# A change to a kernel

A Trainium2 kernel in Tile. Each change is traced through the code before it is run; then its result is given, and at the end why.

## The inputs

From the reference program:

~~~python
D_MODEL = 1024
BATCH = 1
SEQ = 256
DEPTH = 2
DEC_BATCH = 1
DEC_SEQ = 1024
PAST_LEN = 256
GRID_W = 64
EPS = 1e-6
H_A = 8
Q_LORA = 256
KV_LORA = 128
NOPE = 64
ROPE = 32
V_A = 64
D_A = H_A * V_A
ROPE_FREQ = ROPE // 4
ROPE_THETA = 10000.0
Q_BLOCK = 128
H_B = 4
DK_B = 128
DV_B = 128
D_B = H_B * DV_B
CONV_K = 3
CHUNK = 64
D_MIX = D_A + D_B
IN_SIZES = (Q_LORA, KV_LORA, ROPE, D_A, H_B * DK_B, H_B * DK_B, H_B * DV_B, D_B, 2 * H_B, 2 * H_B)
IN_DIM = Q_LORA + KV_LORA + ROPE + D_A + 2 * H_B * DK_B + H_B * DV_B + D_B + 4 * H_B
kernel_name = "hybrid_mla_gdn_diffusion_step"
F32 = jnp.float32
_drawn_inputs = setup_inputs
def setup_inputs(seed: int = 0) -> dict:
    key = jax.random.key(seed)
    ks = jax.random.split(key, 24)
    nrm = lambda k, shape, s: jax.random.normal(k, shape, F32) * s
    dt = jnp.exp(jax.random.uniform(ks[20], (DEPTH, 2, H_B), F32, np.log(1e-3), np.log(1e-1)))
    return {
        "x_prompt": nrm(ks[0], (BATCH, SEQ, D_MODEL), 1.0),
        "x_sample": nrm(ks[1], (DEC_BATCH, DEC_SEQ, D_MODEL), 1.0),
        "cache_ckv": nrm(ks[2], (DEC_BATCH, DEPTH, PAST_LEN, KV_LORA), 1.0),
        "cache_kpe": nrm(ks[3], (DEC_BATCH, DEPTH, PAST_LEN, ROPE), 1.0),
        "state_gdn": nrm(ks[4], (DEC_BATCH, DEPTH, 2, H_B, DK_B, DV_B), 0.1),
        "c": nrm(ks[5], (DEC_BATCH, D_MODEL), 1.0),
        "c_ctx": nrm(ks[6], (D_MODEL,), 1.0),
        "norm_w": 1.0 + nrm(ks[7], (DEPTH, D_MODEL), 0.02),
        "w_ada": nrm(ks[8], (DEPTH, D_MODEL, 3 * D_MODEL), D_MODEL ** -0.5),
        "b_ada": nrm(ks[9], (DEPTH, 3 * D_MODEL), 0.02),
        "w_in": nrm(ks[10], (DEPTH, D_MODEL, IN_DIM), D_MODEL ** -0.5),
        "q_a_norm": 1.0 + nrm(ks[11], (DEPTH, Q_LORA), 0.02),
        "w_qb": nrm(ks[12], (DEPTH, Q_LORA, H_A * (NOPE + ROPE)), Q_LORA ** -0.5),
        "kv_a_norm": 1.0 + nrm(ks[13], (DEPTH, KV_LORA), 0.02),
        "w_kvb": nrm(ks[14], (DEPTH, KV_LORA, H_A * (NOPE + V_A)), KV_LORA ** -0.5),
        "conv_w": nrm(ks[15], (DEPTH, CONV_K, 3 * H_B * DK_B), CONV_K ** -0.5),
        "a_log": jnp.log(jax.random.uniform(ks[16], (DEPTH, 2, H_B), F32, 1.0, 16.0)),
        "dt_bias": dt + jnp.log(-jnp.expm1(-dt)),
        "o_norm": 1.0 + nrm(ks[17], (DEPTH, DV_B), 0.02),
        "w_out": nrm(ks[18], (DEPTH, D_MIX, D_MODEL), D_MIX ** -0.5),
        "final_norm": 1.0 + nrm(ks[19], (D_MODEL,), 0.02),
    }
def setup_inputs(seed=0):
    import zlib
    import numpy as np
    out = dict(_drawn_inputs(seed))
    spreads = {}
    factors = {'cache_ckv': 4.987,
     'cache_kpe': 8.0,
     'q_a_norm': 8.0,
     'o_norm': 6.249,
     'final_norm': 2.829}
    for name, (base, spread) in spreads.items():
        noise = np.random.default_rng([zlib.crc32(name.encode()), seed]).standard_normal(out[name].shape)
        drawn = base * np.exp(spread * noise) if base else spread * noise
        out[name] = __import__('jax').numpy.asarray(drawn.astype(out[name].dtype))
    for name, factor in factors.items():
        out[name] = (out[name] * factor).astype(out[name].dtype)
    return out
~~~

## The kernel

This version passes the check below. Parts that the changes do not touch are left out, as marked.

~~~python
from collections import deque
from contextlib import ExitStack, contextmanager
import numpy as np
import concourse.bass as bass
from concourse import mybir
F32 = mybir.dt.float32
F32R = mybir.dt.float32r
AF = mybir.ActivationFunctionType
ALU = mybir.AluOpType
AX = mybir.AxisListType
PSUM = bass.MemoryType.PSUM
DRAM = bass.MemoryType.DRAM
P = 128
DM = 1024
KD = DM // P
SEQ = 256
NS = 1024
T = SEQ + NS
NT = T // P
PAST = 256
NK = T + PAST
DEPTH = 2
HA = 8
HB = 4
GW = 64
EPS = 1e-6
SCALE = 96.0 ** -0.5
BLK = ((0, 256), (256, 512), (768, 512))
TP = T + 2
NEG = -1e30
XB = 6
WB = 8
TAIL = 6
ORDER = 'misc k0 q0 v0 l0 l1 gb0 lk ga0 k1 q1 v1 k2 q2 v2 k3 q3 v3 gb1 gb2 gb3 ga1 ga2 ga3'
PR = dict(ada=2.2, w=2.5, e=2.4, load=2.3, s=1, g=2, p=2.1, kp=2.2, q2=2.2, lat=1, oa=2.45, rope=2.44, prep0=3, prep=3, vv=3, main=4, fin=2, ex=4, red=3, red0=3, prec=5, ldc=4.5, mm=5, fc=1)
VADD = (3, 7, 11)
VLAST = 1
VWO = 0
PMB = 2
PACE = (0, 0, 0, 1, 2, 3, 4, 4, 5, 6, 7)
def coff(c):
    return c * P + (2 if c >= 2 else 0)
class Thread:
    def __init__(self, prio, gen, t):
        self.prio, self.gen, self.t = prio, gen, t
        self.q, self.wait = deque(), None
class Sched:
    CODE = {"PE": 0, "S": 1, "V": 2, "G": 3, "D": 4}
    LAT = (
# ... lines 50 to 55 left out
    WINDOW, IDLE = 3413, 1000
    clk, wr, rd, pred, hist, pending = {}, {}, {}, {}, {}, {}
    banks = []
    active = None
    bw = 0.0
    spin = None
    busy = deque()
    seq = 0
    half = False
    psum = set()
    def __init__(self):
        self.th = []
        self.flags = set()
        self.t = 0.0
    def add(self, prio, gen):
        Sched.push(lambda: self.th.append(Thread(prio, gen, self.t)))
    def flag(self, name):
        Sched.push(lambda: self.flags.add(name))
    @staticmethod
    def push(f):
        if Sched.active is None:
            f()
        else:
            Sched.active.q.append(f)
    def run(self):
        while self.th:
            best = None
            for t in self.th:
                if t.q:
                    op = t.q[0]
                    if not isinstance(op, Op):
                        r = 0.0
                    elif op.blocker():
                        continue
                    else:
                        r = op.start()
                elif t.wait is None or t.wait in self.flags:
                    r = t.t
                elif t.wait == "bank" and Sched.banks:
                    r = max(t.t, min(Sched.banks))
                else:
                    continue
                if best is None or (r, t.prio) < best[:2]:
                    best = (r, t.prio, t)
            assert best, [(t.gen, t.wait) for t in self.th]
            r, _, t = best
            if t.q:
                if isinstance(t.q[0], Op):
                    self.t = t.t = max(t.t, r)
                Sched.step(t)
                while t.q and isinstance(t.q[0], Op) and t.q[0].half and not t.q[0].blocker():
                    Sched.step(t)
                continue
# ... lines 109 to 116 left out
            self.th = [x for x in self.th if x.q or x.wait != "end"]
            if t.wait == "end" and t.q:
                t.gen, t.wait = iter(()), None
    @contextmanager
    def side(self, prio):
        th, old = Thread(prio, iter(()), self.t), Sched.active
        self.th.append(th)
        Sched.active = th
        yield
        Sched.active = old
    @staticmethod
    def force(op):
        while op in op.thread.q:
            b = op.thread.q[0]
            b = b.blocker() if isinstance(b, Op) else None
            if b:
                Sched.force(b)
            else:
                Sched.step(op.thread)
    @staticmethod
    def step(t):
        op = t.q.popleft()
        if isinstance(op, Op):
            op.emit()
        else:
            op()
    @staticmethod
    def keep_warm(s):
        c = Sched.clk.get("PE", 0.0)
        while Sched.busy and Sched.busy[0][1] < s - Sched.WINDOW:
            Sched.busy.popleft()
        gap = s - c
        idle = max(0, c - max(s - Sched.WINDOW, 0)) - sum(b - max(a, s - Sched.WINDOW) for a, b in Sched.busy)
        n = int((gap - max(150, Sched.IDLE - idle)) / 214)
        for _ in range(n):
            Sched.spin()
        if n > 0:
            Sched.busy.append((c, c + 214 * n))
    @staticmethod
    def after(x, eng):
        return (x >> 3) + Sched.LAT[x & 7][eng] if x else 0
    @staticmethod
    def span(x):
        sh = [int(q) for q in x.tensor.shape]
        n = int(np.prod(sh))
        dram = x.space == DRAM
        row = n if dram else n // sh[0]
        g = 1 if x.space == PSUM else min(max(row // 64, 1), 64)
        if x.space == PSUM:
            Sched.psum.add(x.name)
        if x.name not in Sched.wr:
            Sched.wr[x.name], Sched.rd[x.name] = [0] * (4 * g + 1), [0] * (4 * g + 1)
        ap = [(int(a), int(b)) for a, b in x.ap]
        lo = int(x.offset) % row
        hi = min(lo + sum(a * (b - 1) for a, b in (ap if dram else ap[1:])), row - 1)
        if x.space == PSUM:
            lo, hi = 0, row - 1
        p0 = 0 if dram else int(x.start_partition())
        q0, q1 = (0, 0) if dram else (p0 // 32, (p0 + int(x.shape[0]) - 1) // 32)
        return x.name, [(q * g + lo * g // row, q * g + hi * g // row + 1) for q in range(q0, q1 + 1)]
class Op:
    def __init__(self, call, eng, ns, outs, ins):
        self.call, self.eng, self.ns = call, eng, ns
        self.outs, self.ins = [Sched.span(x) for x in outs], [Sched.span(x) for x in ins]
        self.thread = Sched.active
        self.half = outs[0].start_partition() if eng == "PE" and int(outs[0].shape[0]) <= 64 else None
        self.names = {n for n, _ in self.outs}
        Sched.seq += 1
        self.seq = Sched.seq
        for n, _ in self.outs + self.ins:
            Sched.pending.setdefault(n, []).append(self)
    def blocker(self):
        for n, _ in self.outs:
            for y in Sched.pending[n]:
                if y.seq < self.seq and y.thread is not self.thread:
                    return y
        for n, _ in self.ins:
            for y in Sched.pending[n]:
                if y.seq < self.seq and y.thread is not self.thread and n in y.names:
                    return y
    def start(self):
        s, g = Sched.clk.get(self.eng, 0.0), self.eng
        for n, sp in self.ins:
            for a, b in sp:
                s = max(s, Sched.after(max(Sched.wr[n][a:b]), g))
            if n in Sched.psum:
                x = max(Sched.rd[n])
                if x & 7 != Sched.CODE[g]:
                    s = max(s, Sched.after(x, g))
        for n, sp in self.outs:
            for a, b in sp:
                for x in (Sched.rd, Sched.wr) if g not in ("PE", "D") else (Sched.rd,):
                    x = max(x[n][a:b])
                    if x & 7 != Sched.CODE[g]:
                        s = max(s, Sched.after(x, g))
            p = Sched.pred.get(n)
            if isinstance(p, str):
                s = max(s, Sched.after(max(Sched.wr[p]), g), Sched.after(max(Sched.rd[p]), g))
            elif p is not None:
                s = max(s, p)
        return s
    def emit(self):
        s = self.start()
        if self.eng == "PE":
            if self.half:
                self.ns = 20
            elif Sched.half and self.half is None:
                s += 85
            Sched.half = self.half is not None
        e = s + self.ns
        if self.eng == "PE":
            Sched.keep_warm(s)
            Sched.busy.append((s, e))
        if self.eng == "D":
            e = Sched.bw = max(s + 1100, Sched.bw) + self.ns
        Sched.clk[self.eng] = s + 450 if self.eng == "D" else e
        e = int(e) * 8 + Sched.CODE[self.eng]
        for n, sp in self.ins:
            r = Sched.rd[n]
            for a, b in sp:
                r[a:b] = [max(q, e) for q in r[a:b]]
        for n, sp in self.outs:
            w = Sched.wr[n]
            for a, b in sp:
                w[a:b] = [max(q, e) for q in w[a:b]]
            Sched.pred.pop(n, None)
        for n, _ in self.outs + self.ins:
            Sched.pending[n].remove(self)
        self.call()
class Eng:
    def __init__(self, eng, key):
        self.eng, self.key = eng, key
    def __getattr__(self, name):
        f = getattr(self.eng, name)
        def g(*a, **k):
            aps = [x for x in list(a[1:]) + list(k.values()) if hasattr(x, "start_partition")]
            acc = k.get("accum_out")
            outs = [a[0]] if acc is None else [a[0], acc]
            op = Op(lambda: f(*a, **k), self.key, self.ns(name, a, k, aps), outs, [x for x in aps if x is not acc])
            if Sched.active is None:
                op.emit()
            else:
                Sched.active.q.append(op)
        return g
    def ns(self, name, a, k, aps):
        size = lambda t: int(np.prod(t.shape[1:]))
        n = size(a[0])
        if self.key == "D":
            return int(np.prod(a[0].shape)) * 4 / 360
        if self.key == "PE":
            if name == "transpose":
                return 109
            if n == 1:
                return 214
            f = 0.4219 * (1 if a[2].dtype == F32R else 4)
            return f * max(n, min(int(a[1].shape[1]), 128))
        if name == "tensor_reduce":
            n = size(a[1])
        ptr = sum(size(x) == 1 for x in aps)
        if self.key == "S":
            return 51 + 0.8333 * n + 93 * ptr + 42 * (aps[0].space != PSUM)
        if self.key == "G":
            if k.get("op") == ALU.pow:
                return 300 + 165 * n
            if name == "memset":
                return 40 + 0.86 * n
            return 300 + 3 * n if name == "tensor_scalar" else 150 + 2.105 * n
        fast = name in ("tensor_copy", "tensor_scalar", "memset") and all(x.space != PSUM for x in aps)
        return 67 + n * (0.53 if fast else 6.3 if name == "reciprocal" else 1.045) + 61 * ptr
class Pool:
    def __init__(self, pool, bufs):
        self.pool, self.bufs, self.t0 = pool, bufs, Sched.clk.get("PE", 0.0)
    def tile(self, shape, dtype, tag=None, name=None, bufs=None):
        k = dict(name=name)
        p = self.t0
        if tag is not None:
            k["tag"] = tag
            h = Sched.hist.setdefault((id(self), tag), [])
            b = bufs or self.bufs
            if len(h) >= b:
                p = h[-b]
                while Sched.pending.get(p):
                    Sched.force(Sched.pending[p][0])
        if bufs is not None:
            k["bufs"] = bufs
        t = self.pool.tile(shape, dtype, **k)
        Sched.span(t)
        Sched.pred[t.name] = p
        if tag is not None:
            h.append(t.name)
        return t
def body(tc, I, O):
    nc = tc.nc
    ctx = ExitStack()
    ctx.enter_context(tc.manual_schedule())
    for d in (Sched.clk, Sched.wr, Sched.rd, Sched.pred, Sched.hist, Sched.pending):
        d.clear()
    Sched.banks, Sched.active, Sched.bw = [0.0] * 7, None, 0.0
    Sched.busy.clear()
    def open_pool(stack, name, bufs=1, **k):
        return Pool(stack.enter_context(tc.tile_pool(name=name, bufs=bufs, **k)), bufs)
    PE, V, S, G, SY = Eng(nc.tensor, "PE"), Eng(nc.vector, "V"), Eng(nc.scalar, "S"), Eng(nc.gpsimd, "G"), Eng(nc.sync, "D")
    GD = Eng(nc.gpsimd, "D")
    cp = open_pool(ctx, "cp")
    dp = open_pool(ctx, "dp", space=DRAM)
    pp = open_pool(ctx, "pp", bufs=7, space=PSUM)
    sp = open_pool(ctx, "sp", space=PSUM)
    def bank(name):
        yield "bank"
        Sched.banks.remove(min(Sched.banks))
        t = pp.pool.tile([P, 512], F32, tag="mm", name=name)
        Sched.span(t)
        return t
    def free(t):
        Sched.push(lambda: Sched.banks.append(Sched.after(max(Sched.wr[t.name] + Sched.rd[t.name]), "PE")))
    def const(name, shape):
        t = cp.tile(shape, F32, name=name)
        SY.dma_start(t, I[name])
        return t
    cvec = const("cvec", [P, 2, KD])
    ident = const("ident", [P, P])
    vecs = const("vecs", [P, DEPTH, 12])
    spare = sp.pool.tile([P, P], F32, name="spare")
    Sched.spin = lambda: nc.tensor.matmul(spare, ident, ident, start=True, stop=True)
    twos = cp.tile([P, 64], F32, name="twos")
    V.memset(twos, 2.0)
    pw = cp.tile([P, 2], F32, name="pw")
    V.memset(pw[:, 0:1], -0.5)
    V.memset(pw[:, 1:2], 0.5)
    epsb = cp.tile([P, 1], F32, name="epsb")
    V.memset(epsb, EPS)
    sc = cp.tile([P, KD, 2], F32, name="sc")
    S.activation(sc, cvec.rearrange("p c k -> p k c"), AF.Silu)
    bada = const("bada", [P, DEPTH, 3, KD])
    modG = cp.tile([P, DEPTH, KD, 2], F32, name="modG")
    modA = cp.tile([P, DEPTH, KD, 2], F32, name="modA")
    modB = cp.tile([P, DEPTH, KD, 2], F32, name="modB")
    tri, maskd, cwl = [cp.tile(sh, F32, name=nm) for nm, sh in (("tri", [P, 2, P]), ("maskd", [P, 2, P]), ("convw", [P, DEPTH, 12, 3]))]
    adt = cp.tile([P, DEPTH, 2, 8], F32, name="adt")
    cwh = cp.tile([P, DEPTH, 12, 3], F32, name="cwh")
    neg_ea = cp.tile([P, DEPTH, 8], F32, name="neg_ea")
    onw = cp.tile([P, DEPTH, 1], F32, name="onw")
    def late_const():
        for t, nm in ((cwl, "convw"), (tri, "tri"), (maskd, "maskd")):
            SY.dma_start(t, I[nm])
        SY.dma_start(adt.rearrange("p a b c -> p (a b c)"), I["adt"].to_broadcast([P, DEPTH * 16]))
    def late_math():
        V.tensor_scalar(cwh.rearrange("p a b c -> p (a b c)"), cwl.rearrange("p a b c -> p (a b c)"), 0.5, None, op0=ALU.mult)
        S.activation(neg_ea, adt[:, :, 0, :], AF.Exp)
        V.tensor_scalar(neg_ea, neg_ea, -1.0, None, op0=ALU.mult)
        V.tensor_scalar(onw, vecs[:, :, 11:12], 0.5, None, op0=ALU.mult)
    xs = dp.tile([T, DM], F32, name="xs")
    gates_d = dp.tile([8, P, T], F32, name="gates_d")
    qn_d = dp.tile([P, 2, T], F32, name="qn_d")
    ckv_d = dp.tile([P, T], F32, name="ckv_d")
    kpe_d = dp.tile([32, T], F32, name="kpe_d")
    qpe_d = dp.tile([2, P, T], F32, name="qpe_d")
    o_d = dp.tile([8, P, T], F32, name="o_d")
    gate_d = dp.tile([DEPTH, 2, DM], F32, name="gate_d")
    wz_d = [dp.tile([2, NT, P * P + P], F32, name=f"wz_d{i}") for i in range(2)]
    def rsqrt_act(out, in_, scale=1.0, bias=0.0):
        S.activation(out, in_, AF.Ln, scale=scale, bias=bias)
        S.activation(out, out, AF.Exp, scale=-0.5)
    def ada(l, s, half, load, msb):
        c0 = s * DM + half * 512
        pt = None
        for k in range(KD):
            w = yield from load(l, k, c0)
            if pt is None:
                pt = yield from bank("adap")
            for j in range(4):
                PE.matmul(pt[32 * j : 32 * j + 2, :P], sc[:, k, :], w[:, j * P : (j + 1) * P], start=(k == 0), stop=(k == KD - 1))
            yield 0
        for j in range(4):
            S.copy(msb[32 * j : 32 * j + 2, :], pt[32 * j : 32 * j + 2, :P])
        free(pt)
        yield 0
        pt = yield from bank("modtp")
        PE.transpose(pt[:, 0:P], msb, ident)
        yield 0
        tp = pt[:, 0:P].rearrange("p (j x) -> p j x", x=32)[:, :, 0:2]
        ks = slice(half * 4, half * 4 + 4)
        mod = (modB, modA, modG)[s][:, l, ks]
        V.tensor_tensor(mod, tp, bada[:, l, s, ks].unsqueeze(2).to_broadcast([P, 4, 2]), op=ALU.add)
        free(pt)
        if s == 1:
            V.scalar_tensor_tensor(mod, in0=mod, scalar=1.0, in1=vecs[:, l, ks].unsqueeze(2).to_broadcast([P, 4, 2]), op0=ALU.add, op1=ALU.mult)
        if s == 2 and half:
            for c in range(2):
                SY.dma_start(gate_d[l, c].rearrange("(k p) -> p k", p=P), modG[:, l, :, c])
    def norm_x(x, pool, s2=None):
        ss = pool.tile([P, 1], F32, tag="ss", name="ss", bufs=4)
        if s2 is None:
            junk = pool.tile([P, DM], mybir.dt.bfloat16, tag="junk", name="junk")
            S.activation(junk, x, AF.Square, accum_out=ss)
        else:
            V.tensor_tensor(ss, s2[:, 0:1], s2[:, 1:2], op=ALU.add)
        rs = pool.tile([P, 1], F32, tag="rs", name="rs", bufs=4)
        V.tensor_scalar(ss, ss, 1.0 / DM, EPS, op0=ALU.mult, op1=ALU.add)
        G.tensor_tensor(rs, ss, pw[:, 0:1], op=ALU.pow)
        return rs
    def emit_h(l, t, x, hh, hl, pool, s2):
        b = 0 if t < 2 else 1 if t < 6 else 2
# ... lines 420 to 422 left out
        xn = pool.tile([P, DM], F32, tag="xn", name="xn", bufs=1)
        V.tensor_scalar(xn, x, rs, None, op0=ALU.mult)
        yield 0
        for k0 in (0, 4):
            pt = yield from bank("htp")
            pv = pt.rearrange("p (a b) -> p a b", a=4)
            for i in range(4):
                PE.transpose(pv[:, i, :], xn[:, (k0 + i) * P : (k0 + i + 1) * P], ident)
            yield 0
            hf = pool.tile([P, 4, P], F32, tag="hf", name="hf", bufs=2)
# ... lines 433 to 444 left out
    def alloc_h(hh, hl):
        i = len(hh)
        for q, nm in ((hh, f"hh{i}"), (hl, f"hl{i}")):
            q.append(hp.tile([P, KD, BLK[i][1]], F32R, name=nm, tag=nm))
    carry = []
    def mixer(l, hhl):
# ... lines 451 to 453 left out
        wp = open_pool(ws, f"w{l}", bufs=1, side="right")
        wp.t0 = max(Sched.clk.get(e, 0.0) for e in "SVG")
        kqv_d = [dp.tile([3, P, TP], F32, name=f"kqv_d{l}_{h}") for h in range(HB)]
        ap = bp = None
        kp_d = [dp.tile([NT, 2, P, P], F32, name=f"kp_d{l}_{h}") for h in range(HB)]
        ai_d = [dp.tile([2, NT, 2 * P * P + P], F32, name=f"ai_d{l}_{h}") for h in range(HB)]
        fl = lambda t: t.rearrange("p a b c -> p (a b c)")
        thg = lambda: wp.tile([P, 512], F32, tag="thg", name="thg", bufs=2)
        st = lambda nm, sh=(P, 2, NT, HB): ap.tile(list(sh), F32, tag=nm, name=nm, bufs=1)
# ... lines 463 to 474 left out
        def rows(t, d, c0, m):
            n = int(t.shape[-1])
            a = n // P // P
            return t[d, c0 : c0 + m, : n - P].rearrange("c (p a q) -> p c a q", p=P, a=a)[:, :, 0, :]
        def open_gdn():
            nonlocal ap
            ap = open_pool(gs, f"a{l}", bufs=1)
            if l == 0:
                z = ap.tile([P, 4, 2, P], F32, tag="tt", name="zero", bufs=1)
                G.memset(z, 0.0)
                for w in wz_d:
                    for c0, m in groups:
                        for d in range(2):
                            SY.dma_start(rows(w, d, c0, m), z[:, :m, d])
            sd.flag("gdn")
        def init_thread():
            st = ExitStack()
            ip = open_pool(st, "init", bufs=1)
            xT = [ip.tile([P, KD, n], F32, tag=f"xT{i}", name=f"xT{i}", bufs=1) for i, (_, n) in enumerate(BLK)]
            msb = ip.tile([P, P], F32, tag="msb", name="msb", bufs=1)
            V.memset(msb, 0.0)
            xt, wq = {}, []
            def load_x(t):
                if t >= XB:
                    yield f"x{t-XB}"
                xt[t] = ip.tile([P, DM], F32, tag="x", name="x", bufs=XB)
                SY.dma_start(xt[t], I["x"][t * P : (t + 1) * P, :])
                sd.flag(f"lx{t}")
            def load_w(half, s):
                for k in range(KD):
                    i = len(wq)
                    if i >= WB:
                        yield f"wu{i-WB}"
                    w = ip.tile([P, 512], F32, tag="wada", name="wada", bufs=WB)
                    SY.dma_start(w, I["w_ada"][0, k * P : (k + 1) * P, s * DM + half * 512 : s * DM + half * 512 + 512])
                    wq.append(w)
                    sd.flag(f"lw{i}")
                    yield 0
            def loads():
                for t in range(2):
                    yield from load_x(t)
                yield from load_w(0, 0)
                yield from load_w(0, 1)
                for t in range(2, XB):
                    yield from load_x(t)
                late_const()
                for t in range(XB, NT):
                    yield from load_x(t)
                yield from load_w(1, 0)
                yield from load_w(1, 1)
            def ada_init():
                n = 0
                def get(l, k, c0):
                    nonlocal n
                    if k:
                        sd.flag(f"wu{n-1}")
                    yield f"lw{n}"
                    n += 1
                    return wq[n - 1]
                for half in range(2):
                    for s in range(2):
                        yield from ada(0, s, half, get, msb)
                        sd.flag(f"wu{n-1}")
                    sd.flag(f"mod{half}")
            def n_init():
                for t in range(NT):
                    yield f"lx{t}"
                    rs = norm_x(xt[t], ip)
                    yield 0
                    V.tensor_scalar(xt[t], xt[t], rs, None, op0=ALU.mult)
                    sd.flag(f"n{t}")
# ... lines 546 to 582 left out
        def load_thread(names):
# ... lines 584 to 586 left out
            for i0 in range(0, len(tl), 2):
                raws = []
                for qi, half in tl[i0 : i0 + 2]:
                    M = 80 if names[qi] == "misc" else P
                    raw = wp.tile([P, 4, M], F32, tag="wr", name="wr", bufs=2)
                    SY.dma_start(raw, srcs[names[qi]][:, 4 * half : 4 * half + 4, :])
                    raws.append(raw)
                for i, raw in enumerate(raws, i0):
                    qi, half = tl[i]
                    M = 80 if names[qi] == "misc" else P
                    if i >= 3:
                        yield "rel%d.%d" % tl[i - 3]
                    hi = wp.tile([P, 4, M], F32R, tag="wh", name="wh", bufs=3)
                    lo = wp.tile([P, 4, M], F32R, tag="wl", name="wl", bufs=3)
# ... lines 601 to 606 left out
        def evac_misc(b, c0, n, ps):
            if b == 0:
                st_["zm"] = wp.tile([80, T], F32, tag="z", name="zm", bufs=2)
            S.copy(st_["zm"][:, c0 : c0 + n], ps[:80, :n])
            if b == 2:
                sd.flag("misc")
        def evac_conv(j, h, b, c0, n, ps):
            if b == 0:
                zp = wp.tile([P, T + 4], F32, tag="z", name="zp_sb", bufs=2)
# ... lines 616 to 624 left out
            y = wp.tile([P, 520], F32, tag="yc", name="yc", bufs=2)[:, : e - a]
# ... lines 626 to 628 left out
            th = wp.tile([P, 520], F32, tag="thc", name="thc", bufs=1)
# ... lines 630 to 634 left out
        def evac_gate(i, b, c0, n, ps):
            th = thg()
            S.activation(th[:, :n], ps[:, :n], AF.Tanh, scale=0.5)
            V.scalar_tensor_tensor(th[:, :n], in0=th[:, :n], scalar=1.0, in1=ps[:, :n], op0=ALU.add, op1=ALU.mult)
            SY.dma_start(gates_d[i, :, c0 : c0 + n], th[:, :n])
            if b == 2:
                sd.flag(f"gate{i}")
        def evac_lat(nm, b, c0, n, ps):
            if b == 0:
                lraw[nm] = wp.tile([P, T], F32, tag="z", name=nm, bufs=2)
            S.copy(lraw[nm][:, c0 : c0 + n], ps[:, :n])
            if nm != "l0":
                sd.add(PR['lat'], lat_fin(nm, b, c0, n))
        def lat_fin(nm, b, c0, n):
            raws = [lraw["lk"]] if nm == "lk" else [lraw["l0"], lraw["l1"]]
            w, m = len(raws), n // P
            rc = wp.tile([P, 2, 4], F32, tag="rc", name="rc", bufs=2)
# ... lines 652 to 699 left out
        def e_thread():
            for i in range(3 * 24):
                yield f"ev{i}"
                cur, b, c0, n, ps = evq[i]
                evacs[cur](b, c0, n, ps)
                free(ps)
                yield 0
            sd.flag("evac")
        def ada_thread():
            yield "gdn"
            def load(l, k, c0):
                w = wp.tile([P, 512], F32, tag="wa", name="wa", bufs=1)
                SY.dma_start(w, I["w_ada"][l, k * P : (k + 1) * P, c0 : c0 + 512])
                yield 0
                return w
            msb = wp.tile([P, P], F32, tag="msb", name="msb", bufs=1)
# ... lines 716 to 720 left out
        def w_thread():
# ... lines 722 to 731 left out
            for qi, (cur, bl) in enumerate(steps):
# ... lines 733 to 740 left out
                for qj, halves in todo:
# ... lines 742 to 744 left out
                    M = 80 if cur == "misc" else P
# ... lines 746 to 773 left out
        def s_thread():
# ... lines 775 to 777 left out
            kro = ap.tile([32, T], F32, tag="vtok", name="kro", bufs=1)
            kt2 = ap.tile([64, NS], F32, tag="oT", name="kt2", bufs=1)
            tab = ap.tile([64, NS], F32, tag="ktok", name="tab", bufs=1)
            SY.dma_start(tab, I["tab"])
            mtok = ap.tile([P, NT, 80], F32, tag="bk0", name="mtok", bufs=1)
# ... lines 783 to 800 left out
            t3 = ap.tile([P, 3, 80], F32, tag="wtmp", name="t3", bufs=1)
# ... lines 802 to 850 left out
            grow = ap.tile([80, P], F32, tag="dm", name="grow", bufs=4)
            V.tensor_copy(grow, pr[:80, :P])
            free(pr)
            grow_d = dp.tile([2, NT, HB, P], F32, name=f"grow_d{l}")
# ... lines 855 to 857 left out
        def diag(t, d):
            x = t[d, 0:1]
            n = int(t.shape[-1])
            row = n // P - 1
            return bass.AP(x.tensor, int(x.offset), [[32 * row + 32, 4 * NT], [row, 32], [1, 32]])
        hd = {}
        def gram_thread(h):
# ... lines 865 to 873 left out
            kq = ap.tile([P, 2, TP], F32, tag="kq", name="kq", bufs=2)
            SY.dma_start(kq[:, 0, :], kqv_d[h][0])
            def load_rb(c):
                t = ap.tile([P, 2, P], F32, tag="rb", name="rb", bufs=3)
                SY.dma_start(t, grow_d[:, c, h, :].unsqueeze(0).to_broadcast([P, 2, P]))
                return t
# ... lines 880 to 885 left out
            ktok = ap.tile([P, NT, P], F32, tag="ktok", name="ktok", bufs=1)
            k2 = ap.tile([P, NT], F32, tag="k2", name="k2", bufs=3)
# ... lines 888 to 898 left out
            n2 = ap.tile([P, NT], F32, tag="n2", name="n2", bufs=3)
            V.tensor_scalar(n2, k2, EPS, None, op0=ALU.add)
            nn = ap.tile([P, NT], F32, tag="nn", name="nn", bufs=3)
            G.tensor_tensor(nn, n2, pw[:, 1:2].to_broadcast([P, NT]), op=ALU.pow)
            V.reciprocal(n2, n2)
            bp = ap.tile([P, 2, NT], F32, tag="bp", name="bp", bufs=3)
            kdb = ap.tile([P, 2, NT], F32, tag="kdb", name="kdb", bufs=3)
# ... lines 906 to 917 left out
            for c in range(NT + 1):
                if c < NT:
# ... lines 920 to 926 left out
                    for d in range(2):
                        dm = ap.tile([P, P], F32, tag="dm", name="dm", bufs=4)
# ... lines 929 to 931 left out
                if pend:
                    x, px, pdm, pbk = pend
                    ai = ap.tile([P, 2, 2, P], F32, tag="ai", name="ai", bufs=2)
# ... lines 935 to 941 left out
        def inv_thread(h):
# ... lines 943 to 945 left out
            braw = ap.tile([104, 32, 32], F32, tag="bk0", name="braw", bufs=1)
            blk = ap.tile([104, 32, 32], F32, tag="bk1", name="blk", bufs=1)
# ... lines 948 to 951 left out
            W = ap.tile([104, 32, 32], F32, tag="bk0", name="W", bufs=1)
# ... lines 953 to 955 left out
            for j in range(31):
                n = 31 - j
                tmp = ap.tile([104, 256], F32, tag="wtmp", name="wtmp", bufs=1)
# ... lines 959 to 963 left out
            WP = ap.tile([104, 32, 32], F32, tag="bk1", name="WP", bufs=1)
# ... lines 965 to 969 left out
            for c0, m in groups:
                yield 0
                tt = ap.tile([P, 2, 4, P], F32, tag="tt", name="tt", bufs=1)
                wd = ap.tile([P, 2, 4, P], F32, tag="wd", name="wd", bufs=1)
# ... lines 974 to 1009 left out
        def kp_thread(h, ktok, kdb):
            for c in range(NT):
                t = ap.tile([P, 2, P], F32, tag="kpt", name="kpt", bufs=2)
                for d in range(2):
                    G.tensor_scalar(t[:, d], ktok[:, c, :], kdb[:, d, c : c + 1], None, op0=ALU.mult)
                SY.dma_start(kp_d[h][c].rearrange("d p q -> p d q"), t)
                yield 0
            sd.flag(f"kp{h}")
        def q_thread(h, kq):
            q2 = ap.tile([P, NT], F32, tag="q2", name="q2", bufs=3)
# ... lines 1020 to 1032 left out
        def g_thread(h):
# ... lines 1034 to 1041 left out
            vt = ap.tile([P, TP], F32, tag="oT", name="vt", bufs=1)
            vtok = ap.tile([P, NT, P], F32, tag="vtok", name="vtok", bufs=1)
# ... lines 1044 to 1057 left out
            oT = ap.tile([P, NT, P], F32, tag="oT", name="oT", bufs=1)
# ... lines 1059 to 1061 left out
            for ci, (d, cs, samp) in enumerate(chains):
                state[ci] = None
                if samp:
                    state[ci] = ap.tile([P, P], F32, tag=f"S{ci}", name=f"S{ci}", bufs=2)
                    SY.dma_start(state[ci], I["state_gdn"][0, l, d, h])
            rec = {}
            def steps(n):
                return [(ci, d, cs[n], samp, n == len(cs) - 1) for ci, (d, cs, samp) in enumerate(chains) if n < len(cs) and cs[n] is not None]
            def load_rec(n):
                for ci, d, c, samp, last in steps(n):
                    ti = ap.tile([P, 2, P], F32, tag="ti", name="ti", bufs=6)
                    SY.dma_start(ti, ai_d[h][d, c, : 2 * P * P].rearrange("(p a q) -> p a q", p=P, a=2))
                    kp = None
                    if not (samp and last):
                        kp = ap.tile([P, P], F32, tag="kp", name="kp", bufs=6)
                        SY.dma_start(kp, kp_d[h][c, d])
                    rec[ci, n] = (ti, kp)
            load_rec(0)
            load_rec(1)
            for n in range(8):
# ... lines 1082 to 1085 left out
                ru = [ap.tile([P, 2, 2, P], F32, tag="ru", name="ru", bufs=2) for _ in range((len(act) + 1) // 2)]
# ... lines 1087 to 1117 left out
                for ci, d, c, samp, last in act:
                    if ci in kps:
                        s2 = ap.tile([P, P], F32, tag=f"S{min(ci, 2)}", name=f"S{ci}", bufs=2)
# ... lines 1121 to 1148 left out
            o2 = ap.tile([P, NT], F32, tag="o2", name="o2", bufs=2)
            for c in range(NT):
                jk = ap.tile([P, P], mybir.dt.bfloat16, tag="jk", name="jk", bufs=1)
# ... lines 1152 to 1158 left out
            for c0 in range(0, T, 256):
                pt = yield from bank("otp")
                gt = ap.tile([P, 256], F32, tag="kpt", name="gt", bufs=2)
# ... lines 1162 to 1168 left out
        Kt, Q, vvt, at = [], [], {}, {}
        def pe_rows(s):
# ... lines 1171 to 1173 left out
            ck = bp.tile([P, 2, 32], F32, tag="pe", name="ck", bufs=3) if s else at["ck"]
# ... lines 1175 to 1187 left out
        def open_attn():
            t1 = hp.tile([P, 4096], F32, tag="hh1", name="at1")
            t2 = hp.tile([P, 4096], F32R, tag="hl1", name="at2")
            t3 = hp.tile([P, 2048], F32R, tag="hh0", name="at3")
            t4 = hp.tile([P, 2048], F32, tag="hl0", name="at4")
# ... lines 1193 to 1216 left out
        def open_rest():
# ... lines 1218 to 1220 left out
            t5 = hp.tile([P, 4096], F32R, tag="hh2", name="at5")
            t6 = hp.tile([P, 4096], F32R, tag="hl2", name="at6")
            f6 = t6[:, NK:].bitcast(F32)
            at["ga"] = [f6[:, 0:640], f6[:, 640:1280]]
            at["ob"] = [bp.tile([P, 512], F32, tag=f"ob{i}", name=f"ob{i}") for i in range(2)]
            wv = at["wv"] = bp.tile([P, 512], F32, tag="wv", name="wv")
# ... lines 1227 to 1236 left out
        def rope():
# ... lines 1238 to 1240 left out
            cs_, sn = [wp.tile([P, T], F32, tag="z", name="rt", bufs=2)[:, 0:NS] for _ in range(2)]
            SY.dma_start(cs_, I["tabq"][0])
            SY.dma_start(sn, I["tabq"][1])
            for g in range(2):
                w = wp.tile([P, 520], F32, tag="thc", name="wpe", bufs=1)[:, 0:512].rearrange("p (a b) -> p a b", a=2)
                SY.dma_start(w, I["w_qpe"][l, g])
                yield 0
                for b, (c0, n) in enumerate(BLK):
# ... lines 1249 to 1255 left out
                    A = wp.tile([P, 520], F32, tag="yc", name="ra", bufs=2)[:, :n]
                    if b == 0:
                        S.copy(A, pts[0][:, :n])
                    else:
                        B = wp.tile([P, 520], F32, tag="yc", name="rb_", bufs=2)[:, :n]
# ... lines 1261 to 1268 left out
        def vproj(p):
# ... lines 1270 to 1272 left out
            vv = vvt[p] = bp.tile([P, NK // P, P], F32, tag="vv", name="vv", bufs=2)
# ... lines 1274 to 1282 left out
        def prep(h):
# ... lines 1284 to 1342 left out
            def pace(i):
                if h:
                    yield f"m{h-1}.{PACE[i]}"
# ... lines 1346 to 1366 left out
            md = dp.tile([1, T], F32, name=f"mx_d{l}_{h}")
# ... lines 1368 to 1371 left out
        def main(h):
# ... lines 1373 to 1387 left out
            for kts, c0, n, g0 in ((range(0, 2), 0, P, 0), (range(2, NK // P), SEQ, 512, P)):
                po = yield from bank("po")
                def pv(kt, pe):
                    for x in range(2):
                        PE.matmul(po[64 * x : 64 * x + 64, :n], vv[:, kt, rows], pe[:, x, :n], start=(kt == kts[0]), stop=(kt == kts[-1]))
                prev = acc = None
                for kt in kts:
                    if kts[0]:
                        sd.flag(f"m{h}.{kt-2}")
                    if acc is None:
                        pe = acc = bp.tile([P, 2, 512], F32, tag="pe0", name="pe0", bufs=2)
                    else:
                        pe = bp.tile([P, 2, 512], F32, tag="pe", name="pe", bufs=3)
# ... lines 1401 to 1423 left out
                (V if VLAST else G).tensor_tensor(acc[:, :, :n], acc[:, :, :n], prev[1][:, :, :n], op=ALU.add)
                sd.add(PR['fin'], finish(h, po, acc, n // P, c0, n, ga[:, g0 : g0 + n]))
                yield 0
            sd.flag(f"main{h}")
        def finish(h, po, acc, m, c0, n, ga):
# ... lines 1429 to 1447 left out
            sd.flag(f"ga{h}.{c0}")
            nfin.append(c0)
            if nfin.count(c0) == HA:
                sd.flag(f"attn{c0}")
        def pre_c():
# ... lines 1453 to 1458 left out
            for e in range(8):
                hi = cw.tile([P, DM], F32R, tag=f"woh{e}", name=f"woh{e}")
                lo = cw.tile([P, DM], F32R, tag=f"wol{e}", name=f"wol{e}")
                wo.append((hi, lo))
                for hf in range(2):
                    raw = cx.tile([P, 512], F32, tag="wor", name="wor", bufs=8)
                    sl = slice(hf * 512, hf * 512 + 512)
                    SY.dma_start(raw, I["w_out"][l, e * P : (e + 1) * P, sl])
                    wor.append((hi[:, sl], lo[:, sl], raw))
                    yield 0
                    if len(wor) >= 8:
# ... lines 1470 to 1477 left out
            for t in range(2):
                sq[t] = c0.tile([P, 2], F32, tag=f"sq{t}", name="sq")
# ... lines 1480 to 1482 left out
        def split_wo(w, e):
            hi, lo, raw = w
            S.copy(hi, raw)
            (V if len(wor) % 2 < VWO else G).tensor_tensor(lo, raw, hi.bitcast(F32), op=ALU.subtract)
        def open_c():
            yield "attn0"
            yield f"attn{SEQ}"
            bs.close()
            pc = cc_[1] = open_pool(ps_, f"c{l}", bufs=1, side="right")
            if l == DEPTH - 1:
                cc_["fn"] = hp.tile([P, DM], F32, tag="hh0", name="fn")
                SY.dma_start(cc_["fn"], I["final_norm"].to_broadcast([P, DM]))
            load_gate(2, pc)
            sd.flag("C")
            if l < DEPTH - 1:
                sd.add(6, next_w())
        def load_c():
            for t in range(NT):
                if t == 1:
# ... lines 1502 to 1504 left out
                    m1 = hp.tile([P, 4, DM], F32, tag="hh1", name="m1")
                    n1 = hp.tile([P, 2, 8, P], F32R, tag="hl1", name="n1")
                    x, of, cc_["tm"] = m1[:, 0], m1[:, 1].rearrange("p (a b) -> p a b", a=8), m1[:, 2]
                elif t == 2:
                    yield "tm0"
                    yield "C"
                if t >= 3:
                    yield f"fin{t-3}"
                if t != 1:
                    x = cc_[0 if t % 3 == 0 else 1].tile([P, DM], F32, tag="x", name="x", bufs=1 if t % 3 == 0 else 2)
# ... lines 1515 to 1518 left out
                if t != 1:
                    of = pool.tile([P, 8, P], F32, tag="of", name="of")
# ... lines 1521 to 1525 left out
                else:
                    oh = pool.tile([P, 8, P], F32R, tag="oh", name="oh")
                    ol = pool.tile([P, 8, P], F32R, tag="ol", name="ol")
# ... lines 1529 to 1533 left out
        def load_gate(t, pool):
            gb[t] = pool.tile([P, DM], F32, tag="gbc", name="gbc", bufs=1)
            SY.dma_start(gb[t], gate_d[l, t // 2 : t // 2 + 1, :].to_broadcast([P, DM]))
        def fin(t):
            x = xt[t]
            yield "C"
            pool = cc_[1]
            if l < DEPTH - 1:
                if t in (0, 2, 6):
                    if t:
                        yield f"fin{t-1}"
                    alloc_h(*nxt)
                SY.dma_start(xs[t * P : (t + 1) * P, :], x)
                yield 0
                yield from emit_h(l + 1, t, x, nxt[0], nxt[1], pool, s2[t])
                sd.flag(f"fin{t}")
            else:
                rs = norm_x(x, pool, s2[t])
                yield 0
                y = pool.tile([P, DM], F32, tag="hf", name="y", bufs=2)
                dst = O["y_prompt"][0, t * P : (t + 1) * P, :] if t < 2 else O["y_sample"][0, (t - 2) * P : (t - 1) * P, :]
                for hf in range(2):
                    sl = slice(hf * 512, hf * 512 + 512)
                    V.scalar_tensor_tensor(y[:, sl], in0=x[:, sl], scalar=rs, in1=cc_["fn"][:, sl], op0=ALU.mult, op1=ALU.mult)
                    SY.dma_start(dst[:, sl], y[:, sl])
                sd.flag(f"fin{t}")
        def mm_thread():
            for t in range(NT):
# ... lines 1562 to 1564 left out
                if t < 2:
                    s2[t], jk = sq[t], cc_[0].tile([P, 512], mybir.dt.bfloat16, tag="jk", name="jk")
                else:
                    s2[t], jk = [cc_[1].tile([P, n], d, tag=f"s{n}", name=f"s{n}", bufs=3 if n == 2 else 1) for n, d in ((2, F32), (512, mybir.dt.bfloat16))]
                for hf in range(2):
                    pt = yield from bank("wop")
                    cs = slice(hf * 512, hf * 512 + 512)
                    for e in range(8):
                        for i, (a, w) in enumerate(((oh, wo[e][0]), (oh, wo[e][1]), (ol, wo[e][0]))):
                            PE.matmul(pt, a[:, e, :], w[:, cs], start=(e == 0 and i == 0), stop=(e == 7 and i == 2))
                        yield 0
                    if t == 1:
                        tm = cc_["tm"][:, cs]
                    elif t:
                        tm = cc_[1].tile([P, 512], F32, tag="tm", name="tm", bufs=2)
                    else:
                        tm = cc_[0].tile([P, 512], F32, tag="of", name="tm0")
                    with sd.side(1):
# ... lines 1583 to 1586 left out
                        if hf:
                            sd.add(PR['fc'], fin(t))
                    if not t and hf:
                        sd.flag("tm0")
                sd.flag(f"mm{t}")
        def next_w():
            yield "ld8"
            raw = cc_[0].tile([P, KD, 80], F32, tag="of", name="nraw")
            SY.dma_start(raw, I["w_misc"][l + 1])
            yield "mm8"
            hi, lo = [cc_[0].tile([P, KD, 80], F32R, tag=f"o{i}", name=f"nw{i}") for i in "hl"]
# ... lines 1598 to 1600 left out
            for b, (c0, n) in enumerate(BLK):
                yield f"fin{(1, 5, 9)[b]}"
                ps = yield from bank("zp")
                for k in range(KD):
                    for i, (a, hx) in enumerate(((hi, nxt[0]), (hi, nxt[1]), (lo, nxt[0]))):
                        PE.matmul(ps[:80, :n], a[:, k, :], hx[b][:, k, :], start=(k == 0 and i == 0), stop=(k == KD - 1 and i == 2))
                    yield 0
                carry.append((b, ps))
        cs, ps_ = ExitStack(), ExitStack()
        wo, nfin, nxt, cc_, xt, ot, gb, s2, sq = [], [], ([], []), {}, {}, {}, {}, {}, {}
# ... lines 1611 to 1625 left out
        cs.close()
        return nxt
    hhl = ([], [])
    for _ in BLK:
# ... lines 1630 to 1633 left out
_OUTS = {
# ... lines 1635 to 1640 left out
def layout(inp):
    A = {k: np.asarray(v) for k, v in inp.items()}
    f = np.float32
    R = {}
    R["x"] = np.concatenate([A["x_prompt"][0], A["x_sample"][0]], axis=0)
    sw = np.arange(32).reshape(2, 2, 8)[:, ::-1, :].reshape(32)
    w = A["w_in"]
    tiles = [w[:, :, i * P : (i + 1) * P] for i in range(3)]
    off = dict(ga=416, q=928, k=1440, v=1952, gb=2464, ab=2976)
    for h in range(HB):
        for nm in ("k", "q", "v"):
            tiles.append(w[:, :, off[nm] + h * P : off[nm] + (h + 1) * P])
    for nm in ("ga", "gb"):
        for i in range(4):
            tiles.append(w[:, :, off[nm] + i * P : off[nm] + (i + 1) * P])
    R["w_main"] = np.stack([t.reshape(DEPTH, KD, P, P).transpose(0, 2, 1, 3) for t in tiles], axis=1)
    kp = w[:, :, 384:416]
    misc = np.concatenate([kp, kp[:, :, sw], w[:, :, 2976:2992]], axis=2)
    R["w_misc"] = misc.reshape(DEPTH, KD, P, 80).transpose(0, 2, 1, 3)
    wq = A["w_qb"].reshape(DEPTH, 2, P, HA, 96)
    pe = wq[..., 64:].reshape(DEPTH, 2, P, 2, 4, 32)
    pe = np.concatenate([pe.reshape(DEPTH, 2, P, 2, P), pe[..., sw].reshape(DEPTH, 2, P, 2, P)], axis=-1)
    R["w_qpe"] = pe.transpose(0, 3, 2, 1, 4)
    wkv = A["w_kvb"].reshape(DEPTH, P, HA, 128)
    R["w_hd"] = np.concatenate([wq[..., :64].transpose(0, 3, 2, 1, 4), wkv[..., :64].transpose(0, 2, 1, 3)[:, :, :, None]], axis=3)
    R["w_v"] = wkv[..., 64:].reshape(DEPTH, P, 512)
    cw = A["conv_w"].reshape(DEPTH, 3, 3, HB, P)
    cw = cw[:, :, [1, 0, 2]]
    R["convw"] = cw.transpose(4, 0, 3, 2, 1).reshape(P, DEPTH, 12, 3)
    col = lambda v, n: v.reshape(DEPTH, n, P).transpose(2, 0, 1)
    R["vecs"] = np.concatenate([col(A["norm_w"], 8), col(A["q_a_norm"], 2), col(A["kv_a_norm"], 1), col(A["o_norm"], 1)], axis=2)
    R["bada"] = A["b_ada"].reshape(DEPTH, 3, KD, P).transpose(3, 0, 1, 2)
    R["cvec"] = np.stack([A["c_ctx"].reshape(KD, P).T, A["c"][0].reshape(KD, P).T], axis=1)
    R["adt"] = np.stack([A["a_log"].reshape(DEPTH, 8), A["dt_bias"].reshape(DEPTH, 8)], axis=1).reshape(1, -1)
    R["final_norm"] = A["final_norm"].reshape(1, DM)
# ... lines 1676 to 1691 left out
def kernel(**inputs):
    import concourse.bacc as bacc
    import concourse.tile as tile
    from concourse.bass_utils import run_bass_kernel_spmd
    arrays = layout(inputs)
    nc = bacc.Bacc("TRN2", target_bir_lowering=False, num_devices=1)
    ins = {k: nc.dram_tensor("in_" + k, v.shape, F32, kind="ExternalInput").ap() for k, v in arrays.items()}
    outs = {k: nc.dram_tensor("out_" + k, s, F32, kind="ExternalOutput").ap() for k, s in _OUTS.items()}
    with tile.TileContext(nc) as tc:
        body(tc, ins, outs)
    r = run_bass_kernel_spmd(nc, [{"in_" + k: v for k, v in arrays.items()}], core_ids=[0])
    return tuple(r.results[0]["out_" + k] for k in _OUTS)
~~~

## The check

Each version is built for the chip and then run in the instruction-level simulator with its race detector on. The run must end, and the outputs must be finite and agree with the reference within bounds. A version can fail by a data race, a semaphore race, a deadlock, NaN or inf, wrong values, a read of memory that it has not written, or a refusal by the build. The simulator fills memory that was never written with NaN and refuses most reads of bytes that still belong to an earlier tile. Tile gives a tile its slot at its first write; tiles of one tag take their slots in the order in which the code first writes them, while other ready work may be reordered; a deadlock over slots is found when the kernel is built. The race detector takes semaphore waits and drains, with what follows from them, as order. Queue order serves between TensorE's matmuls and transposes, except in the row-tile case below; on another engine it does not order a compute instruction's write after an earlier compute instruction's read, whatever the distance. It also counts as data races, when nothing orders them, two engines on one PSUM bank and 32-partition quadrant, reads included; two matmuls from different row tiles of one tiling mode into one bank and quadrant; and two Pool instructions in which different Q7 cores both read or both write the same 16 partitions, the cores being counted from each operand's start partition. A wait on an engine's compute instruction covers its earlier compute instructions. Most reads of SBUF or PSUM bytes last written under another tensor's name are refused, padding included.

## Change 1, to the kernel above

~~~diff
--- before.py
+++ after.py
@@ -61,7 +61,7 @@
     spin = None
     busy = deque()
     seq = 0
-    half = False
+    half = None
     psum = set()
     def __init__(self):
         self.th = []
@@ -180,6 +180,7 @@
         self.outs, self.ins = [Sched.span(x) for x in outs], [Sched.span(x) for x in ins]
         self.thread = Sched.active
         self.half = outs[0].start_partition() if eng == "PE" and int(outs[0].shape[0]) <= 64 else None
+        self.issue = 450
         self.names = {n for n, _ in self.outs}
         Sched.seq += 1
         self.seq = Sched.seq
@@ -196,6 +197,8 @@
                     return y
     def start(self):
         s, g = Sched.clk.get(self.eng, 0.0), self.eng
+        if g == "PE" and (self.half is None) != (Sched.half is None):
+            s += 92 if Sched.half is None else 200
         for n, sp in self.ins:
             for a, b in sp:
                 s = max(s, Sched.after(max(Sched.wr[n][a:b]), g))
@@ -218,18 +221,18 @@
     def emit(self):
         s = self.start()
         if self.eng == "PE":
-            if self.half:
-                self.ns = 20
-            elif Sched.half and self.half is None:
-                s += 85
-            Sched.half = self.half is not None
+            n = self.outs[0][0]
+            if self.half is not None:
+                if Sched.half not in (None, (n, self.half)) and Sched.half[0] == n:
+                    self.ns = 8
+            Sched.half = None if self.half is None else (n, self.half)
         e = s + self.ns
         if self.eng == "PE":
             Sched.keep_warm(s)
             Sched.busy.append((s, e))
         if self.eng == "D":
             e = Sched.bw = max(s + 1100, Sched.bw) + self.ns
-        Sched.clk[self.eng] = s + 450 if self.eng == "D" else e
+        Sched.clk[self.eng] = s + self.issue if self.eng == "D" else e
         e = int(e) * 8 + Sched.CODE[self.eng]
         for n, sp in self.ins:
             r = Sched.rd[n]
@@ -253,23 +256,42 @@
             acc = k.get("accum_out")
             outs = [a[0]] if acc is None else [a[0], acc]
             op = Op(lambda: f(*a, **k), self.key, self.ns(name, a, k, aps), outs, [x for x in aps if x is not acc])
+            if self.key == "D":
+                op.issue = max(450, self.descriptors(a[0], a[1])[0])
             if Sched.active is None:
                 op.emit()
             else:
                 Sched.active.q.append(op)
         return g
+    @staticmethod
+    def descriptors(o, i):
+        runs = []
+        for x in (o, i):
+            r = 1
+            for a, b in reversed([(int(a), int(b)) for a, b in x.ap][0 if x.space == DRAM else 1 :]):
+                if a != r and b != 1:
+                    break
+                r *= b
+            runs.append(r)
+        n = int(np.prod(o.shape))
+        r = min(*runs, n)
+        return n // r, 4 * r
     def ns(self, name, a, k, aps):
         size = lambda t: int(np.prod(t.shape[1:]))
         n = size(a[0])
         if self.key == "D":
-            return int(np.prod(a[0].shape)) * 4 / 360
+            m, b = self.descriptors(a[0], a[1])
+            return m * (160 if b < 16 else 8 + b / 26 + (9 if b < 512 else 0)) / 16
         if self.key == "PE":
             if name == "transpose":
                 return 109
             if n == 1:
                 return 214
-            f = 0.4219 * (1 if a[2].dtype == F32R else 4)
-            return f * max(n, min(int(a[1].shape[1]), 128))
+            if a[2].dtype == F32R:
+                return 0.4545 * max(n, 128)
+            if int(a[0].shape[0]) <= 32 and n < 128:
+                return 0.84 * n
+            return 1.676 * max(n, min(int(a[1].shape[1]), 128))
         if name == "tensor_reduce":
             n = size(a[1])
         ptr = sum(size(x) == 1 for x in aps)
@@ -402,8 +424,12 @@
         if s == 1:
             V.scalar_tensor_tensor(mod, in0=mod, scalar=1.0, in1=vecs[:, l, ks].unsqueeze(2).to_broadcast([P, 4, 2]), op0=ALU.add, op1=ALU.mult)
         if s == 2 and half:
-            for c in range(2):
-                SY.dma_start(gate_d[l, c].rearrange("(k p) -> p k", p=P), modG[:, l, :, c])
+            yield 0
+            pt = yield from bank("modtp")
+            PE.transpose(pt[0 : 2 * KD, 0:P], modG[:, l].rearrange("p k c -> p (k c)"), ident)
+            S.copy(msb[0 : 2 * KD, :], pt[0 : 2 * KD, 0:P])
+            free(pt)
+            SY.dma_start(gate_d[l].rearrange("c (k p) -> k c p", p=P), msb[0 : 2 * KD, :])
     def norm_x(x, pool, s2=None):
         ss = pool.tile([P, 1], F32, tag="ss", name="ss", bufs=4)
         if s2 is None:
@@ -1539,9 +1565,9 @@
             yield "C"
             pool = cc_[1]
             if l < DEPTH - 1:
+                if t:
+                    yield f"fin{t-1}"
                 if t in (0, 2, 6):
-                    if t:
-                        yield f"fin{t-1}"
                     alloc_h(*nxt)
                 SY.dma_start(xs[t * P : (t + 1) * P, :], x)
                 yield 0
~~~

### Trace

1. The diff, hunk by hunk.
- `Sched.half` starts as `None` instead of `False`: scheduler state only.
- `Op.issue = 450`: a model constant.
- `Op.start` adds 92 or 200 ns when TensorE changes between half and full outputs: model time only.
- `Op.emit` stores `(n, self.half)` in `Sched.half`, sets `ns = 8` in one case, and advances the DMA clock by `self.issue`.
- `Eng.g` sets `op.issue` from the new `descriptors`; `ns` has new DMA and matmul costs. No tile is touched.
- `ada`, case `s == 2 and half`: two DMAs from `modG` are replaced by a new PSUM tile (tag "mm", name "modtp"), a transpose into `pt[0:16, 0:128]`, a ScalarE copy into `msb[0:16, :]`, and one DMA `msb[0:16]` to `gate_d[l]`.
- `fin`: the wait `fin{t-1}` now holds for every `t > 0` of layer 0, not only t = 2 and 6.

2. Can the new Python code raise? `descriptors` walks `x.ap` from the last dim. For the broadcast source of `load_gate`, pairs `[0,128],[1,1024]`: r = 1024, then `a = 0 != r` with `b != 1` breaks. n = 131072, result (128, 4096). r starts at 1 and is multiplied by counts of at least 1, so `n // r` is defined. In `emit`, `Sched.half not in (None, (n, self.half))` is tested first, so `Sched.half[0]` is never taken on `None`. `body` does not reset `Sched.half`, but `kernel` calls `body` once.

3. What do the new costs change? They change the order in which `run` emits ops, and the count of `spin` matmuls into `spare`, in its own pool `sp`. The threads still advance only on `t.wait in self.flags` or a free bank. Across threads, `blocker` holds an op behind any earlier-created conflicting op on the same name. `Pool.tile` forces pending ops of `h[-b]` before reusing a tag slot. Tile then derives the semaphores from the emitted order. A read created before its producer would be missed only if a flag were lacking, and most flag lines are left out (w_thread, main, g_thread, load_c and others), so this cannot be traced further.

4. Bank count in `ada`. Tokens start at 7 (`[0.0] * 7`, `bufs=7`). The second `pt` is released by `free(pt)` after `V.tensor_tensor(mod, tp, ...)`, before the third `bank("modtp")`. The thread therefore holds one bank at a time, as before. The third is released after `S.copy`. One more take, one more release: the count returns to 7.

5. The transpose operand. `modG` is `[128, 2, 8, 2]`, 32 floats per partition. `modG[:, l]` starts at element 16·l; k has step 2 and c has step 1, so `(k c)` merges to one run of 16 with step 1. Column j = 2k + c. The input is `[128, 16]` fp32 in SBUF with `ident` `[128, 128]`; the output is `[16, 128]` fp32 at partition 0 of a PSUM bank, 512 bytes per partition. A `[128,16]` input transposes to `[16,128]`, which matches `pt[0 : 2 * KD, 0:P]`.

6. Who writes those 16 columns first? `mod = (modB, modA, modG)[s][:, l, ks]` with `ks` 0:4 for half 0 and 4:8 for half 1. The removed DMA read `modG[:, l, :, c]` over all k at the same point, so the set of bytes is unchanged: both halves of layer l. The call order sits in ada_thread, left out. Both writes and the transpose are in one thread queue, emitted in order, and Tile adds the VectorE-to-TensorE wait.

7. TensorE neighbours. The transpose contracts over 128 partitions from partition 0, so it is not a row tile. It has a PSUM tile of its own, and two live tiles never share a bank. With 16 output rows `self.half = 0`; the loop `while t.q and ... t.q[0].half` treats 0 as false, so no extra stepping follows. Nothing accumulates into this bank.

8. The copy. `S.copy(msb[0:16, :], pt[0:16, 0:P])` reads exactly the 16 × 128 elements that the transpose wrote, with ScalarE, which may read PSUM. It overwrites `msb` rows 0 to 15 after `PE.transpose(pt[:, 0:P], msb, ident)` read them; that write after read crosses engines on one tile and gets Tile's wait.

9. Does the dirtied `msb` harm a later `ada` call? Rows 2 to 15 now hold gate values instead of zero. A later call rewrites rows 32j and 32j+1, transposes all of `msb`, and reads `tp = ...("p (j x) -> p j x", x=32)[:, :, 0:2]`, columns 0, 1, 32, 33, 64, 65, 96, 97. Columns 2 to 15 carry finite values that nobody reads. A later `S.copy` into rows 0:2 follows the DMA's read through Tile's tracking of `msb`. In init_thread `s` runs over `range(2)`, so the branch is never met with the pool `ip`.

10. The DMA's index map. `gate_d[l]` is `[2, 1024]`, at offset 2048·l. The view `c (k p) -> k c p` has pairs `[128,8],[1024,2],[1,128]`. In order, run r = 2k + c lands at c·1024 + k·128. Source partition r holds `modG[p, l, k, c]` for p = 0..127.
- r = 0: offset 0, k = 0, c = 0.
- r = 1: offset 1024, c = 1.
- r = 7: k = 3, c = 1, offset 1408.
- r = 15: offset 1920 to 2047.

The old DMA put `modG[p, l, k, c]` at c·1024 + k·128 + p, the same address. All 2048 elements are named once, which the Trainium skill ("DMA: Bandwidth & Descriptors") requires of a destination. The same page warns that SBUF-side patterns take partitions from dim 0 only; `msb[0:16, :]` does, and the blocking is on the DRAM side.

11. Are the operand shapes acceptable? The destination is `[8, 2, 128]`, the source `[16, 128]`: 2048 fp32 each, with a common last run of 128 elements (512 bytes), but different rank. Every fully printed DMA of the kernel matches shapes through a rearrange or a broadcast. The Trainium skill describes the engine count as a divisor of both slowest dims (8 and 16 give k = 8), which allows the two sides to differ, and mentions DMAs whose sides are split differently. What the builder checks is not stated. No printed line shows a refusal; the question stays open as a risk.

12. Readers of `gate_d`. `load_gate` reads `gate_d[l, t // 2]` in the output phase; `open_c` calls it after `attn0` and `attn256`. The DMA is created one bank wait later than before. ada_thread starts on "gdn", far ahead of attention's end, and once the write is emitted Tile orders the read after it. The lines joining ada_thread to that phase are left out.

13. The new `fin` wait: can it cycle? fin(t) is added by mm_thread at `hf = 1` of t. fin(0) waits on "C" only; fin(1) on `fin0`; fin(5) on `fin4`; fin(9) on `fin8`. `load_c` for t waits on `fin{t-3}`, which needs only lower indices. fin holds no bank while waiting. `next_w` takes banks after `fin1`, `fin5`, `fin9` and keeps three of seven, leaving banks for "htp". The chain points strictly downward, and the last layer skips it. The wait also stops two `emit_h` threads from interleaving on the one-slot tag "xn".

14. Weighing. No certain fault was found. SBUF use is unchanged. The riskiest new access is the DMA from `msb[0:16]` into the `k c p` view of `gate_d[l]`; its addresses are closed by `rearrange("p k c -> p (k c)")` giving row 2k + c. The open risks, in order of meeting: a build refusal of the differing shapes, then a slot deadlock or stale read from the new emission order in unseen lines. Neither follows from the printed code, so the forecast is a pass.

Verdict before the run: it passes the check (chance of passing: 66 in 100).

### Result

The version passed the check.

## Why change 1 passed

A near version deadlocked:

~~~text
DeadlockException: Deadlock detected!
Tile xn_11190 (needed by I-11201, InstTensorScalarPtr from kernel.py::258) is waiting for a slot of tag 'xn' (without tag= or offset=, a tile's tag is its name) of pool 'c0' (bufs=1); all of that tag's slots are held by xn_11147.
Tile of_11295 (needed by I-11297, InstDMACopy from kernel.py::258) is waiting for a slot of tag 'of' (without tag= or offset=, a tile's tag is its name) of pool 'c00' (bufs=1); all of that tag's slots are held by of_11141.
If the tiles on a line above must be live at the same time, raise bufs= for their tag or give some of them another tag.
  line 1726, in kernel: with tile.TileContext(nc) as tc:
~~~

From that version to this one:

~~~diff
--- before.py
+++ after.py
@@ -1566,7 +1566,7 @@
             pool = cc_[1]
             if l < DEPTH - 1:
+                if t:
+                    yield f"fin{t-1}"
                 if t in (0, 2, 6):
-                    if t:
-                        yield f"fin{t-1}"
                     alloc_h(*nxt)
                 SY.dma_start(xs[t * P : (t + 1) * P, :], x)
~~~

The change could most easily have broken in `fin`, where the new cost model alters the order in which threads emit. `emit_h` takes `xn = pool.tile([P, DM], F32, tag="xn", name="xn", bufs=1)`, then yields and waits for "htp" banks before its transposes read `xn`. `Pool.tile` forces only ops already created (`while Sched.pending.get(p)`), so reads that a thread has yet to create are not forced. If a second `fin` thread enters `emit_h` in that gap, its write to the new `xn` can be emitted ahead of the old tile's reads, and `tc.manual_schedule()` keeps each engine in its emitted order.

The rule comes from the code and the message: a one-slot tag cannot hold two live tiles. The near version waited on `fin{t-1}` only for t = 2 and 6, and deadlocked: xn_11190, needed by I-11201 (likely `V.tensor_scalar(xn, x, rs, ...)`), waits on tag 'xn' of pool 'c0', held by xn_11147. These are likely two consecutive t; the message does not give them. The wait of of_11295 is likely downstream.

`if t: yield f"fin{t-1}"` closes this, since `sd.flag(f"fin{t}")` is queued behind all ops of `emit_h`. The original kernel had the narrow wait too; likely only its old modelled timing kept the threads apart.

The trace in hindsight. The forecast was right. Step 13 decided it: the wait chain points downward, and it keeps two `emit_h` threads off the one-slot tag "xn". The trace gave that one closing sentence, and step 14 ranked the `gate_d` DMA as the riskiest place, while the near run shows "xn" was the live hazard. Two steps overstate. Step 3 says that threads advance only on a flag or a free bank, but `run` also resumes a thread whose `t.wait is None`. Step 11 says that every printed DMA matches shapes through a rearrange or a broadcast, but `SY.dma_start(kq[:, 0, :], kqv_d[h][0])` matches with neither. Step 3 also missed that `Pool.tile` cannot force reads that are not yet created. The pass settles step 11: the build accepts `[8, 2, 128]` from `[16, 128]`, and the simulator's values agree with step 10's map; the chip is not run. Steps 3, 6 and 12 rested on left-out lines; the pass settles them for this emission order only.

To carry over. When the cost model of a hand-written scheduler changes, check each `bufs=1` tag whose tile is held across a `yield` in a thread that can run in several instances. Unless `bufs=` is raised or the tiles get other tags, a flag, not modelled timing, should keep the next instance from allocating before the earlier one's reads are emitted.
